# Projection weight buffering, and the attention and RWKV scratch storage resized to make room for it

A Trainium2 kernel in Tile, reviewed for correctness before it was run.

## The reference

~~~python
import jax, jax.numpy as jnp
from jax import lax
import numpy as np
D_MODEL = 1024
BATCH = 1
SEQ = 2048
DEPTH = 1
DEC_BATCH = 8
DEC_SEQ = 16
PAST_LEN = 4096
CHUNK = 64
WINDOW = 128
WIN_CHUNKS = WINDOW // CHUNK
HEAD_DIM = 64
ATT_HEADS = 8
ATT_KV_HEADS = 2
ATT_GROUP = ATT_HEADS // ATT_KV_HEADS
ATT_SCALE = HEAD_DIM ** -0.5
ROPE_THETA = 10000.0
RWKV_HEADS = 8
RWKV_N = 64
RWKV_W = RWKV_HEADS * RWKV_N
DECAY_LORA = 64
AAA_LORA = 64
GATE_LORA = 160
D_FF = 4 * D_MODEL
ATT_Q = ATT_HEADS * HEAD_DIM
ATT_KV = ATT_KV_HEADS * HEAD_DIM
ATT_COLS = ATT_Q + 2 * ATT_KV
RWKV_COLS = 3 * RWKV_W + DECAY_LORA + AAA_LORA + GATE_LORA
IN_COLS = ATT_COLS + RWKV_COLS
MIX_W = ATT_Q + RWKV_W
RWKV_SPLITS = (RWKV_W, 2 * RWKV_W, 3 * RWKV_W, 3 * RWKV_W + DECAY_LORA, 3 * RWKV_W + DECAY_LORA + AAA_LORA)
NORM_EPS = 1e-6
GN_EPS = 64e-5
kernel_name = 'hymba_swa_sink_rwkv7_stream_step'
def _rms(x, g, eps=NORM_EPS):
    xf = x.astype(jnp.float32)
    y = xf * lax.rsqrt(jnp.mean(xf * xf, axis=-1, keepdims=True) + eps)
    return (y * g.astype(jnp.float32)).astype(x.dtype)
def _rope(x, pos):
    half = HEAD_DIM // 2
    inv = ROPE_THETA ** (-jnp.arange(half, dtype=jnp.float32) / half)
    ang = pos.astype(jnp.float32)[:, None] * inv[None, :]
    cos = jnp.cos(ang)[:, None, :]
    sin = jnp.sin(ang)[:, None, :]
    xf = x.astype(jnp.float32)
    x1, x2 = xf[..., :half], xf[..., half:]
    return jnp.concatenate([x1 * cos - x2 * sin, x2 * cos + x1 * sin], axis=-1).astype(x.dtype)
def _sink_probs(s, sink):
    m = jnp.maximum(jnp.max(s, axis=-1), sink)
    p = jnp.exp(s - m[..., None])
    denom = jnp.sum(p, axis=-1) + jnp.exp(sink - m)
    return p / denom[..., None]
def _swa_prompt(q, k, v, sinks):
    B, S = q.shape[:2]
    nc = S // CHUNK
    span = (WIN_CHUNKS + 1) * CHUNK
    qb = q.reshape(B, nc, CHUNK, ATT_KV_HEADS, ATT_GROUP, HEAD_DIM)
    pad = ((0, 0), (WIN_CHUNKS * CHUNK, 0), (0, 0), (0, 0))
    kp = jnp.pad(k, pad).reshape(B, nc + WIN_CHUNKS, CHUNK, ATT_KV_HEADS, HEAD_DIM)
    vp = jnp.pad(v, pad).reshape(B, nc + WIN_CHUNKS, CHUNK, ATT_KV_HEADS, HEAD_DIM)
    kb = jnp.concatenate([kp[:, j:j + nc] for j in range(WIN_CHUNKS + 1)], axis=2)
    vb = jnp.concatenate([vp[:, j:j + nc] for j in range(WIN_CHUNKS + 1)], axis=2)
    s = jnp.einsum('bnqkgd,bnskd->bnkgqs', qb, kb, preferred_element_type=jnp.float32) * ATT_SCALE
    key_chunk = jnp.arange(nc)[:, None] + jnp.arange(span)[None, :] // CHUNK - WIN_CHUNKS
    s = jnp.where((key_chunk >= 0)[None, :, None, None, None, :], s, -jnp.inf)
    sink = sinks.reshape(ATT_KV_HEADS, ATT_GROUP)[:, :, None].astype(jnp.float32)
    pr = _sink_probs(s, sink)
    o = jnp.einsum('bnkgqs,bnskd->bnqkgd', pr.astype(vb.dtype), vb, preferred_element_type=jnp.float32)
    return o.reshape(B, S, ATT_Q).astype(q.dtype)
def _swa_sample(q, k_all, v_all, sinks):
    B, T = q.shape[:2]
    qg = q.reshape(B, T, ATT_KV_HEADS, ATT_GROUP, HEAD_DIM)
    s = jnp.einsum('btkgd,bskd->bkgts', qg, k_all, preferred_element_type=jnp.float32) * ATT_SCALE
    sink = sinks.reshape(ATT_KV_HEADS, ATT_GROUP)[:, :, None].astype(jnp.float32)
    pr = _sink_probs(s, sink)
    o = jnp.einsum('bkgts,bskd->btkgd', pr.astype(v_all.dtype), v_all, preferred_element_type=jnp.float32)
    return o.reshape(B, T, ATT_Q).astype(q.dtype)
def _wkv_scan(r, w, k, v, a, b, s0):
    def step(S, inp):
        r_t, w_t, k_t, v_t, a_t, b_t = inp
        sa = jnp.einsum('bhij,bhj->bhi', S, a_t)
        S = S * w_t[:, :, None, :] + sa[..., None] * b_t[:, :, None, :] + v_t[..., None] * k_t[:, :, None, :]
        y = jnp.einsum('bhij,bhj->bhi', S, r_t)
        return S, y
    xs = tuple(jnp.moveaxis(t, 1, 0) for t in (r, w, k, v, a, b))
    s_last, ys = lax.scan(step, s0.astype(jnp.float32), xs)
    return jnp.moveaxis(ys, 0, 1), s_last
def _rwkv(p_rw, shift_prev, wkv0, shift_mu, decay_w0, decay_w2, iclr_a0, iclr_a2, gate_g2,
          k_k, k_a, r_k, lnx_g, lnx_b):
    B, T = p_rw.shape[:2]
    f32 = jnp.float32
    prev = jnp.concatenate([shift_prev[:, None, :].astype(p_rw.dtype), p_rw[:, :-1]], axis=1)
    xs = p_rw + (prev - p_rw) * shift_mu
    r, k, v, wd, ad, gd = jnp.split(xs, RWKV_SPLITS, axis=-1)
    w = -jax.nn.softplus(-(decay_w0 + jnp.tanh(wd) @ decay_w2)) - 0.5
    a = jax.nn.sigmoid(iclr_a0 + ad @ iclr_a2)
    g = jax.nn.sigmoid(gd) @ gate_g2
    heads = lambda t: t.reshape(B, T, RWKV_HEADS, RWKV_N).astype(f32)
    kk = heads(k * k_k)
    kk = kk / jnp.maximum(jnp.sqrt(jnp.sum(kk * kk, axis=-1, keepdims=True)), 1e-12)
    k = k * (1 + (a - 1) * k_a)
    rh, kh, vh, ah = heads(r), heads(k), heads(v), heads(a)
    decay = jnp.exp(-jnp.exp(heads(w)))
    y, wkv = _wkv_scan(rh, decay, kh, vh, -kk, kk * ah, wkv0)
    mu = jnp.mean(y, axis=-1, keepdims=True)
    var = jnp.mean(jnp.square(y - mu), axis=-1, keepdims=True)
    y = ((y - mu) * lax.rsqrt(var + GN_EPS)).reshape(B, T, RWKV_W) * lnx_g.astype(f32) + lnx_b.astype(f32)
    bonus = jnp.sum(rh * kh * r_k.astype(f32), axis=-1, keepdims=True) * vh
    y = (y + bonus.reshape(B, T, RWKV_W)) * g.astype(f32)
    return y.astype(p_rw.dtype), wkv, p_rw[:, -1]
def _layer(x, pos, k_past, v_past, shift_prev, wkv0, ln1_g, w_in, q_norm_g, k_norm_g, attn_sinks,
           shift_mu, decay_w0, decay_w2, iclr_a0, iclr_a2, gate_g2, k_k, k_a, r_k, lnx_g, lnx_b,
           w_out, ln2_g, w_up, w_down):
    B, T, _ = x.shape
    h = _rms(x, ln1_g)
    p = h @ w_in
    q, k, v, p_rw = jnp.split(p, (ATT_Q, ATT_Q + ATT_KV, ATT_COLS), axis=-1)
    q = _rope(_rms(q.reshape(B, T, ATT_HEADS, HEAD_DIM), q_norm_g), pos)
    k = _rope(_rms(k.reshape(B, T, ATT_KV_HEADS, HEAD_DIM), k_norm_g), pos)
    v = v.reshape(B, T, ATT_KV_HEADS, HEAD_DIM)
    if k_past is None:
        att = _swa_prompt(q, k, v, attn_sinks)
        rows = min(WINDOW, T)
        new_k, new_v = k[:, T - rows:], v[:, T - rows:]
    else:
        k_all = jnp.concatenate([k_past.astype(k.dtype), k], axis=1)
        v_all = jnp.concatenate([v_past.astype(v.dtype), v], axis=1)
        att = _swa_sample(q, k_all, v_all, attn_sinks)
        new_k, new_v = k, v
    rw, wkv, shift_last = _rwkv(p_rw, shift_prev, wkv0, shift_mu, decay_w0, decay_w2, iclr_a0, iclr_a2,
                                gate_g2, k_k, k_a, r_k, lnx_g, lnx_b)
    x = x + jnp.concatenate([att, rw], axis=-1) @ w_out
    u = jax.nn.relu(_rms(x, ln2_g) @ w_up)
    x = x + (u * u) @ w_down
    return x, new_k, new_v, wkv, shift_last
def setup_inputs(seed: int = 0) -> dict:
    key = jax.random.key(seed)
    ks = iter(jax.random.split(key, 32))
    nrm = lambda shape, scale: jax.random.normal(next(ks), shape, jnp.float32) * scale
    L = DEPTH
    kv_rows = min(WINDOW, PAST_LEN)
    return {
        'x_prompt': nrm((BATCH, SEQ, D_MODEL), 1.0),
        'x_sample': nrm((DEC_BATCH, DEC_SEQ, D_MODEL), 1.0),
        'cache_attn_k': nrm((L, DEC_BATCH, kv_rows, ATT_KV_HEADS, HEAD_DIM), 1.0),
        'cache_attn_v': nrm((L, DEC_BATCH, kv_rows, ATT_KV_HEADS, HEAD_DIM), 1.0),
        'state_rwkv_wkv': nrm((L, DEC_BATCH, RWKV_HEADS, RWKV_N, RWKV_N), 0.3),
        'state_rwkv_shift': nrm((L, DEC_BATCH, RWKV_COLS), 1.0),
        'ln1_g': 1.0 + nrm((L, D_MODEL), 0.02),
        'w_in': nrm((L, D_MODEL, IN_COLS), D_MODEL ** -0.5),
        'q_norm_g': 1.0 + nrm((L, HEAD_DIM), 0.02),
        'k_norm_g': 1.0 + nrm((L, HEAD_DIM), 0.02),
        'attn_sinks': nrm((L, ATT_HEADS), 0.5),
        'shift_mu': jax.random.uniform(next(ks), (L, RWKV_COLS), jnp.float32),
        'decay_w0': -1.0 + nrm((L, RWKV_W), 0.5),
        'decay_w2': nrm((L, DECAY_LORA, RWKV_W), 0.5 * DECAY_LORA ** -0.5),
        'iclr_a0': nrm((L, RWKV_W), 0.3),
        'iclr_a2': nrm((L, AAA_LORA, RWKV_W), 0.5 * AAA_LORA ** -0.5),
        'gate_g2': nrm((L, GATE_LORA, RWKV_W), GATE_LORA ** -0.5),
        'k_k': 0.85 + nrm((L, RWKV_W), 0.02),
        'k_a': 1.0 + nrm((L, RWKV_W), 0.02),
        'r_k': nrm((L, RWKV_HEADS, RWKV_N), 0.1),
        'lnx_g': 1.0 + nrm((L, RWKV_W), 0.02),
        'lnx_b': nrm((L, RWKV_W), 0.02),
        'w_out': nrm((L, MIX_W, D_MODEL), MIX_W ** -0.5),
        'ln2_g': 1.0 + nrm((L, D_MODEL), 0.02),
        'w_up': nrm((L, D_MODEL, D_FF), D_MODEL ** -0.5),
        'w_down': nrm((L, D_FF, D_MODEL), D_FF ** -0.5),
    }
def reference(x_prompt, x_sample, cache_attn_k, cache_attn_v, state_rwkv_wkv, state_rwkv_shift,
              ln1_g, w_in, q_norm_g, k_norm_g, attn_sinks, shift_mu, decay_w0, decay_w2, iclr_a0, iclr_a2,
              gate_g2, k_k, k_a, r_k, lnx_g, lnx_b, w_out, ln2_g, w_up, w_down):
    Bp, Tp = x_prompt.shape[:2]
    Bs, Ts = x_sample.shape[:2]
    pos_p = jnp.arange(Tp)
    pos_s = PAST_LEN + jnp.arange(Ts)
    hp, hs = x_prompt, x_sample
    p_k, p_v, p_wkv, p_shift = [], [], [], []
    s_k, s_v, s_wkv, s_shift = [], [], [], []
    for l in range(DEPTH):
        lw = (ln1_g[l], w_in[l], q_norm_g[l], k_norm_g[l], attn_sinks[l], shift_mu[l], decay_w0[l],
              decay_w2[l], iclr_a0[l], iclr_a2[l], gate_g2[l], k_k[l], k_a[l], r_k[l], lnx_g[l], lnx_b[l],
              w_out[l], ln2_g[l], w_up[l], w_down[l])
        zero_shift = jnp.zeros((Bp, RWKV_COLS), hp.dtype)
        zero_wkv = jnp.zeros((Bp, RWKV_HEADS, RWKV_N, RWKV_N), jnp.float32)
        hp, a1, a2, a3, a4 = _layer(hp, pos_p, None, None, zero_shift, zero_wkv, *lw)
        hs, b1, b2, b3, b4 = _layer(hs, pos_s, cache_attn_k[l], cache_attn_v[l], state_rwkv_shift[l],
                                    state_rwkv_wkv[l], *lw)
        p_k.append(a1); p_v.append(a2); p_wkv.append(a3); p_shift.append(a4)
        s_k.append(b1); s_v.append(b2); s_wkv.append(b3); s_shift.append(b4)
    return (hp, hs, jnp.stack(p_k), jnp.stack(p_v), jnp.stack(p_wkv), jnp.stack(p_shift),
            jnp.stack(s_k), jnp.stack(s_v), jnp.stack(s_wkv), jnp.stack(s_shift))
_drawn_inputs = setup_inputs
def setup_inputs(seed=0):
    import zlib
    import numpy as np
    out = dict(_drawn_inputs(seed))
    spreads = {}
    factors = {'q_norm_g': 195.335,
     'attn_sinks': 200.0,
     'k_k': 200.0,
     'k_a': 2.816,
     'lnx_g': 21.335,
     'lnx_b': 22.635,
     'ln2_g': 9.598,
     'r_k': 5.211}
    for name, (base, spread) in spreads.items():
        noise = np.random.default_rng([zlib.crc32(name.encode()), seed]).standard_normal(out[name].shape)
        drawn = base * np.exp(spread * noise) if base else spread * noise
        out[name] = __import__('jax').numpy.asarray(drawn.astype(out[name].dtype))
    for name, factor in factors.items():
        out[name] = (out[name] * factor).astype(out[name].dtype)
    return out
~~~

## The kernel before

This version deadlocked:

~~~text
DeadlockException: Deadlock detected!
Tile rp_3208 (needed by I-3209, InstDMACopy from kernel.py::149) is waiting for a slot of tag 'rp' (without tag= or offset=, a tile's tag is its name) of pool 'att' (bufs=1); all of that tag's slots are held by rp_3102.
Tile wh_152 (needed by I-156, InstTensorCopy from kernel.py::94) is waiting for a slot of tag 'wh' (without tag= or offset=, a tile's tag is its name) of pool 'inp' (bufs=3); all of that tag's slots are held by wh_134, wh_140, wh_146.
Tile x_356 (needed by I-357, InstDMACopy from kernel.py::104) is waiting for a slot of tag 'x' (without tag= or offset=, a tile's tag is its name) of pool 'inp' (bufs=1); all of that tag's slots are held by x_290.
Tile acc_302 (needed by I-303, InstMatmult from kernel.py::116) is waiting for a slot of tag 'acc' (without tag= or offset=, a tile's tag is its name) of pool 'psP' (bufs=2); all of that tag's slots are held by acc_196, acc_262.
If the tiles on a line above must be live at the same time, raise bufs= for their tag or give some of them another tag.
  line 944, in kernel: with _tile.TileContext(nc, schedule_with_timeline_sim=True) as tc:
~~~

Parts that the change does not touch are left out, as marked.

~~~python
from contextlib import ExitStack
import concourse.bass as bass
import concourse.tile as tile
from concourse import mybir
from concourse._compat import with_exitstack
F32 = mybir.dt.float32
F32R = mybir.dt.float32r
BF16 = mybir.dt.bfloat16
AF = mybir.ActivationFunctionType
ALU = mybir.AluOpType
AX = mybir.AxisListType
P = 128
D = 1024
NTP = 16
SMP = 16
NT = 17
H = 8
QKV = 768
RW = 1824
INC = QKV + RW
FF = 4096
DECAY_C = 0.6065306597126334
NORM_EPS = 1e-6
GN_EPS = 64e-5
W_PIECES = [256, 256, 256] + [304] * 6
CST = 724
W_OFFS = [0, 256, 512] + [QKV + 304 * i for i in range(6)]
# ... lines 28 to 36 left out
):
    nc = tc.nc
    PS = bass.MemoryType.PSUM
# ... lines 40 to 42 left out
    dram = ctx.enter_context(tc.tile_pool(name="dram", bufs=1, space=bass.MemoryType.DRAM))
    pd = [dram.tile([P, INC], F32, name=f"pd{t}") for t in range(NT)]
    mr = [dram.tile([P, D], F32, name=f"mr{t}") for t in range(NT)]
    gconst = ctx.enter_context(tc.tile_pool(name="gconst", bufs=1))
    cs_t = gconst.tile([P, CST], F32, name="cst")
# ... lines 48 to 57 left out
    mhalf = gconst.tile([P, 16], F32, name="mhalf")
    gp.memset(mhalf, -0.5)
    def rms_rstd(pool, ss, n, scale, eps, tag):
        ms = pool.tile([P, n], F32, name=tag + "_ms", bufs=2)
        ve.tensor_scalar(out=ms, in0=ss, scalar1=scale, scalar2=eps, op0=ALU.mult, op1=ALU.add)
        rs = pool.tile([P, n], F32, name=tag + "_rs", bufs=2)
        gp.tensor_tensor(out=rs, in0=ms, in1=mhalf[:, 0:n], op=ALU.pow)
        return rs
    def evac_split(hi, lo, src):
        ac.copy(out=hi, in_=src)
        ve.tensor_tensor(out=lo, in0=src, in1=hi.bitcast(F32), op=ALU.subtract)
    def pool(stack, name, **kw):
        kw.setdefault("reuse_waits", "tile")
        return stack.enter_context(tc.tile_pool(name=name, bufs=1, **kw))
    def hd(ap):
        return ap.rearrange("p (h d) -> p h d", d=64)
    rst = ExitStack()
    psR = pool(rst, "psR", space=PS, side="right")
    con = pool(rst, "con1", side="right")
    pst_ = ExitStack()
    pcon = pool(pst_, "con0")
    ip = pool(pst_, "inp")
    psP = pool(pst_, "psP", space=PS)
    skb = pcon.tile([P, 5], F32, name="skb")
    sy.dma_start(out=skb, in_=sinks)
    nskb = pcon.tile([P, 5], F32, name="nskb")
    ve.tensor_scalar(out=nskb, in0=skb, scalar1=-1.0, scalar2=None, op0=ALU.mult)
    qgb = pcon.tile([P, 64], F32, name="qgb")
    sy.dma_start(out=qgb, in_=qg.partition_broadcast(P))
    kgb = pcon.tile([P, 64], F32, name="kgb")
    sy.dma_start(out=kgb, in_=kg.partition_broadcast(P))
    ve.tensor_scalar(out=qgb, in0=qgb, scalar1=0.125, scalar2=None, op0=ALU.mult)
    g1c = pcon.tile([P, 8], F32, name="g1c")
    sy.dma_start(out=g1c, in_=g1)
    def split_w(ws, wh, wl, src):
        sy.dma_start(out=ws, in_=src)
        ac.copy(out=wh, in_=ws)
        gp.tensor_tensor(out=wl, in0=ws, in1=wh.bitcast(F32), op=ALU.subtract)
    def evac_gain(hi, lo, src, gain):
        for k in range(4):
            ac.activation(out=hi[:, k], in_=src[:, k], func=AF.Copy, scale=gain[:, k:k + 1])
            ve.scalar_tensor_tensor(out=lo[:, k], in0=src[:, k], scalar=gain[:, k:k + 1], in1=hi[:, k].bitcast(F32),
                                    op0=ALU.mult, op1=ALU.subtract)
    hT = {}
    def norm_tile(t):
        xt = ip.tile([P, D], F32, name="x")
        sy.dma_start(out=xt, in_=x_rows(t))
        hh = ip.tile([P, 8, P], F32R, name="hh", bufs=5)
        hl = ip.tile([P, 8, P], F32R, name="hl", bufs=5)
        ss = ip.tile([P, 1], F32, name="ss", bufs=2)
        junk = ip.tile([P, 2 * 304], F32, name="ws", bufs=2).bitcast(BF16)[:, 0:D]
        ac.activation(out=junk, in_=xt, func=AF.Square, accum_out=ss)
        rs = rms_rstd(ip, ss, 1, 1.0 / D, NORM_EPS, "xr")
        ve.tensor_scalar(out=xt, in0=xt, scalar1=rs, scalar2=None, op0=ALU.mult)
        for f in range(2):
            ps = psP.tile([P, 4, P], F32, name="acc", bufs=2)
            for k in range(4):
                c0 = (f * 4 + k) * P
                pe.transpose(ps[:, k], xt[:, c0:c0 + P], ident)
            evac_gain(hh[:, f * 4:f * 4 + 4], hl[:, f * 4:f * 4 + 4], ps, g1c[:, f * 4:f * 4 + 4])
        hT[t] = (hh, hl)
    def load_piece(i):
        n = W_PIECES[i]
        out = []
        for q in range(4):
            src = wq[i, q] if i < 3 else wp[i - 3, q]
            wh = ip.tile([P, 2 * 304], F32R, name="wh", bufs=3)[:, 0:2 * n]
            wl = ip.tile([P, 2 * 304], F32R, name="wl", bufs=3)[:, 0:2 * n]
            ws = ip.tile([P, 2 * 304], F32, name="ws", bufs=2)[:, 0:2 * n]
            split_w(ws, wh, wl, src)
            out.append((wh, wl))
        return out
    def project(i, ws, t):
        n = W_PIECES[i]
        hh, hl = hT[t]
        acc = psP.tile([P, 512], F32, name="acc", bufs=2)
        for q in range(4):
            wh, wl = ws[q]
            for k in range(2):
                kk = q * 2 + k
                c = slice(k * n, (k + 1) * n)
                for m, (a, b) in enumerate(((hh, wh), (hh, wl), (hl, wh))):
                    pe.matmul(acc[:, 0:n], a[:, kk], b[:, c],
                              start=(kk == 0 and m == 0), stop=(kk == 7 and m == 2))
        ev = ip.tile([P, 304], F32, name="ev", bufs=2)
        ac.copy(out=ev[:, 0:n], in_=acc[:, 0:n])
        sy.dma_start(out=pd[t][:, W_OFFS[i]:W_OFFS[i] + n], in_=ev[:, 0:n])
    def qk_rope(t, ap):
        qk = ap.tile([P, 10, 64], F32, name="qk", bufs=1)
        sy.dma_start(out=qk, in_=pd[t][:, 0:640].rearrange("p (h d) -> p h d", d=64))
        rp = ap.tile([P, 2, 64], F32, name="rp", bufs=1)
        sy.dma_start(out=rp, in_=rope[t].rearrange("p (a d) -> p a d", a=2))
        t2 = ap.tile([P, 10, 64], F32, name="t2", bufs=1)
        ac.activation(out=t2, in_=qk, func=AF.Square)
        ss = ap.tile([P, 10], F32, name="qss", bufs=1)
        ve.tensor_reduce(out=ss, in_=t2, axis=AX.X, op=ALU.add)
        rs = rms_rstd(ap, ss, 10, 1.0 / 64, NORM_EPS, "qr")
        ve.tensor_tensor(out=qk, in0=qk, in1=rs.unsqueeze(2).broadcast_to([P, 10, 64]), op=ALU.mult)
        gp.tensor_tensor(out=qk[:, 0:8], in0=qk[:, 0:8], in1=qgb.unsqueeze(1).broadcast_to([P, 8, 64]), op=ALU.mult)
        gp.tensor_tensor(out=qk[:, 8:10], in0=qk[:, 8:10], in1=kgb.unsqueeze(1).broadcast_to([P, 2, 64]), op=ALU.mult)
        for a in range(2):
            o, i = slice(32 * a, 32 * a + 32), slice(32 - 32 * a, 64 - 32 * a)
            ve.tensor_tensor(out=t2[:, :, o], in0=qk[:, :, i],
                             in1=rp[:, 1, o].unsqueeze(1).broadcast_to([P, 10, 32]), op=ALU.mult)
        ve.tensor_tensor(out=qk, in0=qk, in1=rp[:, 0].unsqueeze(1).broadcast_to([P, 10, 64]), op=ALU.mult)
        ve.tensor_tensor(out=qk, in0=qk, in1=t2, op=ALU.add)
        return qk
    att_state = {}
    def att_tile(t, ap):
        qk = qk_rope(t, ap)
        qkf = qk.rearrange("p h d -> p (h d)")
        if t == NTP - 1:
            sy.dma_start(out=prompt_k, in_=qkf[:, 512:640])
            sy.dma_start(out=prompt_v, in_=pd[t][:, 640:768])
        psq = psP.tile([P, 4, P], F32, name="att", bufs=2)
        for g in range(4):
            pe.transpose(psq[:, g], qkf[:, g * P:(g + 1) * P], ident)
        qT = ap.tile([P, 2, 4, 64], F32, name="qT", bufs=1)
        ac.copy(out=qT.rearrange("p c g x -> p g c x"), in_=psq.rearrange("p g (c x) -> p g c x", c=2))
        psk = psP.tile([P, 4, P], F32, name="att", bufs=2)
        pe.transpose(psk[:, 0], qkf[:, 512:640], ident)
        kw = ap.tile([P, 2 * P], F32, name="kw", bufs=2)
        ac.copy(out=kw[:, P:2 * P], in_=psk[:, 0])
        vx = ap.tile([P, 3, P], F32, name="vx", bufs=2)
        sy.dma_start(out=vx[:, 0], in_=pd[t][:, 640:768])
        sy.dma_start(out=vx[64:128, 1], in_=pd[t][0:64, 640:768])
        sy.dma_start(out=vx[0:64, 2], in_=pd[t][64:128, 640:768])
        vprev = None
        if t > 0:
            kprev, vprev = att_state["kw"], att_state["vx"]
            gp.tensor_copy(out=kw[:, 0:P], in_=kprev[:, P:2 * P])
            sy.dma_start(out=vx[0:64, 1], in_=pd[t - 1][64:128, 640:768])
        att_state["kw"], att_state["vx"] = kw, vx
        O = ap.tile([P, 2, 2, 2, 64], F32, name="O", bufs=1)
        for par in range(2):
            if t == 0:
                k0, nk = P, 64 * (par + 1)
            else:
                k0, nk = 64 * par, 192
            na = nk if nk <= 128 else 128
            if t == 0:
                vb = [(0, na, vx[0:na, 0])]
            else:
                vb = [(0, 128, vprev[:, 0] if par == 0 else vx[:, 1]),
                      (128, 64, vx[0:64, 0] if par == 0 else vx[0:64, 2])]
            nmx = ap.tile([P, 4], F32, name="nmx", bufs=2)
            pss = []
            for kv in range(2):
                ps = psP.tile([P, 2, 256], F32, name="att", bufs=2)
                pss.append(ps)
                hk = slice(64 * kv, 64 * kv + 64)
                for gpi in range(2):
                    pe.matmul(ps[:, gpi, 0:nk],
                              qT[hk, par, 2 * gpi:2 * gpi + 2].rearrange("p g x -> p (g x)"),
                              kw[hk, k0:k0 + nk], start=True, stop=True)
                ve.tensor_reduce(out=nmx[:, 2 * kv:2 * kv + 2], in_=ps[:, :, 0:nk], axis=AX.X, op=ALU.max)
            ve.scalar_tensor_tensor(out=nmx, in0=nmx, scalar=-1.0, in1=nskb[:, 0:4], op0=ALU.mult, op1=ALU.min)
            pr = ap.tile([P, 4, 192], F32, name="pr", bufs=1)
            den = ap.tile([P, 4], F32, name="den", bufs=2)
            for j in range(4):
                ac.activation(out=pr[:, j, 0:nk], in_=pss[j // 2][:, j % 2, 0:nk], func=AF.Exp,
                              bias=nmx[:, j:j + 1], scale=1.0, accum_out=den[:, j:j + 1])
            es = ap.tile([P, 4], F32, name="es", bufs=2)
            ve.tensor_tensor(out=es, in0=skb[:, 0:4], in1=nmx, op=ALU.add)
            ac.activation(out=es, in_=es, func=AF.Exp)
            ve.tensor_tensor(out=den, in0=den, in1=es, op=ALU.add)
            ve.reciprocal(out=den, in_=den)
            PT = ap.tile([P, 2, 4, P], F32, name="PT", bufs=1)
            for bi, (c0, kn, vv) in enumerate(vb):
                pst = psP.tile([P, 4, P], F32, name="att", bufs=2)
                for j in range(4):
                    pe.transpose(pst[0:kn, j], pr[:, j, c0:c0 + kn], ident)
                if bi == 0:
                    ac.copy(out=PT[0:kn, bi], in_=pst[0:kn])
                else:
                    ve.tensor_copy(out=PT[0:kn, bi], in_=pst[0:kn])
            po = psP.tile([P, 512], F32, name="att", bufs=2)[:, 0:256].rearrange("p (j d) -> p j d", j=4)
            for j in range(4):
                kv = j // 2
                for bi, (c0, kn, vv) in enumerate(vb):
                    pe.matmul(po[:, j], PT[0:kn, bi, j], vv[:, kv * 64:kv * 64 + 64],
                              start=(bi == 0), stop=(bi == len(vb) - 1))
            for hf in range(2):
                q = slice(64 * hf, 64 * hf + 64)
                ve.tensor_tensor(
                    out=O[64 * par:64 * par + 64, :, :, hf],
                    in0=po[q].rearrange("p (kv g) d -> p kv g d", kv=2),
                    in1=den[q].rearrange("p (kv g) -> p kv g", kv=2).unsqueeze(3).broadcast_to([64, 2, 2, 64]),
                    op=ALU.mult)
        sy.dma_start(out=mr[t][:, 0:512], in_=O.rearrange("p a b c d -> p (a b c d)"))
    def att_sample(sp):
        ap = sp
        t = SMP
        qk = qk_rope(t, ap)
        qkf = qk.rearrange("p h d -> p (h d)")
        sy.dma_start(out=sample_k, in_=qkf[:, 512:640])
        sy.dma_start(out=sample_v, in_=pd[t][:, 640:768])
        psq = psP.tile([P, 4, P], F32, name="att", bufs=2)
        for g in range(4):
            pe.transpose(psq[:, g], qkf[:, g * P:(g + 1) * P], ident)
        qT = sp.tile([P, 8, 4, 16], F32, name="sqT")
        ac.copy(out=qT.rearrange("p s g x -> p g s x"), in_=psq.rearrange("p g (s x) -> p g s x", s=8))
        psk = psP.tile([P, 4, P], F32, name="att", bufs=2)
        pe.transpose(psk[:, 0], qkf[:, 512:640], ident)
        kT = sp.tile([P, P], F32, name="skT")
        ac.copy(out=kT, in_=psk[:, 0])
        vn = sp.tile([P, 8, P], F32, name="svn")
        for s in range(8):
            sy.dma_start(out=vn[0:16, s], in_=pd[t][16 * s:16 * s + 16, 640:768])
        o = sp.tile([P, 8, 64], F32, name="so_att")
        for s in range(8):
            ck = sp.tile([P, P], F32, name="ck", bufs=2)
            cv = sp.tile([P, P], F32, name="cv", bufs=2)
            sy.dma_start(out=ck, in_=cache_k[s])
            sy.dma_start(out=cv, in_=cache_v[s])
            pck = psP.tile([P, 4, P], F32, name="att", bufs=2)
            pe.transpose(pck[:, 0], ck, ident)
            kc = sp.tile([P, 144], F32, name="kc", bufs=2)
            ac.copy(out=kc[:, 0:128], in_=pck[:, 0])
            gp.tensor_copy(out=kc[:, 128:144], in_=kT[:, 16 * s:16 * s + 16])
            ps = psP.tile([P, 512], F32, name="att", bufs=2)
            for kv in range(2):
                hk = slice(64 * kv, 64 * kv + 64)
                pe.matmul(ps[hk, 0:144], qT[hk, s].rearrange("p g x -> p (g x)"), kc[hk], start=True, stop=True)
            nm = sp.tile([P, 1], F32, name="snm", bufs=2)
            ve.tensor_reduce(out=nm, in_=ps[:, 0:144], axis=AX.X, op=ALU.max)
            ve.scalar_tensor_tensor(out=nm, in0=nm, scalar=-1.0, in1=nskb[:, 4:5], op0=ALU.mult, op1=ALU.min)
            pr = sp.tile([P, 144], F32, name="spr", bufs=2)
            den = sp.tile([P, 1], F32, name="sden", bufs=2)
            ac.activation(out=pr, in_=ps[:, 0:144], func=AF.Exp, bias=nm, scale=1.0, accum_out=den)
            es = sp.tile([P, 1], F32, name="ses", bufs=2)
            ve.tensor_tensor(out=es, in0=skb[:, 4:5], in1=nm, op=ALU.add)
            ac.activation(out=es, in_=es, func=AF.Exp)
            ve.tensor_tensor(out=den, in0=den, in1=es, op=ALU.add)
            ve.reciprocal(out=den, in_=den)
            pst = psP.tile([P, 4, P], F32, name="att", bufs=2)
            pe.transpose(pst[:, 0], pr[:, 0:128], ident)
            pe.transpose(pst[0:16, 1], pr[:, 128:144], ident)
            PT = sp.tile([P, 2, P], F32, name="sPT", bufs=2)
            ac.copy(out=PT[:, 0], in_=pst[:, 0])
            ve.tensor_copy(out=PT[0:16, 1], in_=pst[0:16, 1])
            po = psP.tile([P, 512], F32, name="att", bufs=2)
            for kv in range(2):
                hk = slice(64 * kv, 64 * kv + 64)
                pe.matmul(po[hk, 0:64], PT[:, 0, hk], cv[:, hk], start=True, stop=False)
                pe.matmul(po[hk, 0:64], PT[0:16, 1, hk], vn[0:16, s, hk], start=False, stop=True)
            ve.tensor_scalar(out=o[:, s], in0=po[:, 0:64], scalar1=den, scalar2=None, op0=ALU.mult)
        for j in range(8):
            sy.dma_start(out=mr[t][:, 64 * j:64 * j + 64].rearrange("(s t) d -> t s d", s=8),
                         in_=o[16 * j:16 * j + 16])
    rwc = {}
    def rw_constants():
        def bcast(v, n, name):
            tl = con.tile([P, n], F32, name=name)
            sy.dma_start(out=tl, in_=v.partition_broadcast(P))
            return tl
        mub = bcast(mu, RW, "mub")
        kkb = bcast(kkv, 512, "kkb")
        ka2 = bcast(kav, 512, "ka2")
        rkb = bcast(rkv, 512, "rkb")
        ve.tensor_scalar(out=ka2, in0=ka2, scalar1=0.5, scalar2=None, op0=ALU.mult)
        lngb = bcast(lng, 512, "lngb")
        lnbb = bcast(lnb, 512, "lnbb")
        Wt = con.tile([P, 512], F32, name="Wt")
        sy.dma_start(out=Wt[0:65], in_=wt)
        At = con.tile([P, 512], F32, name="At")
        sy.dma_start(out=At[0:65], in_=at)
        G2 = con.tile([P, 512], F32, name="G2")
        sy.dma_start(out=G2, in_=gg2)
        sy.dma_start(out=Wt[96:128], in_=gg2b)
        LW = con.tile([P, P], F32, name="LW")
        LA = con.tile([P, P], F32, name="LA")
        gp.memset(LW[64:65], 1.0)
        gp.memset(LA[64:65], 1.0)
        E3 = con.tile([P, 512], F32, name="E3")
        gp.memset(E3, 1.0)
        so = [con.tile([P, 16, 64], F32, name=f"so{i}") for i in range(2)]
        for i in range(2):
            gp.memset(so[i], 0.0)
        EX = con.tile([P, 272], F32, name="EX")
        gp.memset(EX, 0.0)
        WS = con.tile([P, 544], F32, name="WS")
        gp.memset(WS, 0.0)
        rwc.update(locals())
    def rw_prep(t, rp):
        mub, kkb, ka2, rkb = (rwc["mub"], rwc["kkb"], rwc["ka2"], rwc["rkb"])
        Wt, At, G2, LW, LA, E3 = (rwc[n] for n in ("Wt", "At", "G2", "LW", "LA", "E3"))
        smp = t == SMP
        z = 1 if smp else 0
        xs = rp.tile([P, 2048], F32, name="xs")[:, 0:RW]
        if smp:
            for s in range(8):
                sy.dma_start(out=xs[16 * s:16 * s + 1], in_=st_shift[s:s + 1])
                sy.dma_start(out=xs[16 * s + 1:16 * s + 16], in_=pd[t][16 * s:16 * s + 15, QKV:INC])
        else:
            sy.dma_start(out=xs[1:128], in_=pd[t][0:127, QKV:INC])
            if t == 0:
                gp.memset(xs[0:1], 0.0)
            else:
                sy.dma_start(out=xs[0:1], in_=pd[t - 1][127:128, QKV:INC])
        for c0, c1 in ((1536, RW), (512, 1024), (0, 512), (1024, 1536)):
            c = slice(c0, c1)
            pc = rp.tile([P, 512], F32, name="pc", bufs=2)[:, 0:c1 - c0]
            sy.dma_start(out=pc, in_=pd[t][:, QKV + c0:QKV + c1])
            gp.tensor_tensor(out=xs[:, c], in0=xs[:, c], in1=pc, op=ALU.subtract)
            ve.tensor_tensor(out=xs[:, c], in0=xs[:, c], in1=mub[:, c], op=ALU.mult)
            ve.tensor_tensor(out=xs[:, c], in0=xs[:, c], in1=pc, op=ALU.add)
        xr, xk, xv = xs[:, 0:512], xs[:, 512:1024], xs[:, 1024:1536]
        def t512(name, bufs=1):
            return rp.tile([P, 512], F32, name=name, bufs=bufs)
        def tmp():
            return t512("tm", 2)
        ps = psR.tile([P, 4, P], F32, name="rk", bufs=2)
        pe.transpose(ps[:, 0], xs[:, 1536:1664], ident)
        pe.transpose(ps[:, 1], xs[:, 1664:1792], ident)
        pe.transpose(ps[0:32, 2], xs[:, 1792:1824], ident)
        LG = rp.tile([P, 2, P], F32, name="LG")
        ac.activation(out=LW[0:64], in_=ps[0:64, 0], func=AF.Tanh)
        ac.activation(out=LG[:, 0], in_=ps[:, 1], func=AF.Tanh, scale=0.5)
        ac.activation(out=LG[96:128, 1], in_=ps[0:32, 2], func=AF.Tanh, scale=0.5)
        ac.copy(out=LA[0:64], in_=ps[64:128, 0])
        ve.tensor_scalar(out=LG[:, 0], in0=LG[:, 0], scalar1=0.5, scalar2=0.5, op0=ALU.mult, op1=ALU.add)
        ve.tensor_scalar(out=LG[96:128, 1], in0=LG[96:128, 1], scalar1=0.5, scalar2=0.5, op0=ALU.mult, op1=ALU.add)
        zw = psR.tile([P, 512], F32, name="rk", bufs=2)
        pe.matmul(zw, LW[0:65], Wt[0:65], start=True, stop=True)
        th = tmp()
        ac.activation(out=th, in_=zw, func=AF.Tanh, scale=0.5)
        za = psR.tile([P, 512], F32, name="rk", bufs=2)
        pe.matmul(za, LA[0:65], At[0:65], start=True, stop=True)
        ta = t512("ta")
        ac.activation(out=ta, in_=za, func=AF.Tanh, scale=0.5)
        cs = psR.tile([P, 512], F32, name="rk", bufs=2)
        pe.matmul(cs, tri[z], th, start=True, stop=True)
        E1, E2 = t512("E1"), t512("E2")
        ac.activation(out=E1, in_=cs, func=AF.Exp, scale=-0.5 * DECAY_C, bias=bias_m[z])
        ac.activation(out=E2, in_=cs, func=AF.Exp, scale=0.5 * DECAY_C, bias=bias_p[z])
        if smp:
            gp.memset(E3, 1.0)
            for s in range(8):
                sy.dma_start(out=E3[16 * s + 1:16 * s + 16], in_=E1[16 * s:16 * s + 15])
        else:
            sy.dma_start(out=E3[1:64], in_=E1[0:63])
            sy.dma_start(out=E3[65:128], in_=E1[64:127])
        pg = psR.tile([P, 512], F32, name="rk", bufs=2)
        pe.matmul(pg, LG[:, 0], G2, start=True, stop=False)
        pe.matmul(pg, LG[96:128, 1], Wt[96:128], start=False, stop=True)
        gs = t512("gs")
        ac.copy(out=gs, in_=pg)
        kk = t512("kk")
        tm = tmp()
        gp.tensor_tensor(out=kk, in0=xk, in1=kkb, op=ALU.mult)
        ac.activation(out=tm, in_=kk, func=AF.Square)
        s8 = rp.tile([P, 8], F32, name="s8", bufs=2)
        ve.tensor_reduce(out=s8, in_=hd(tm), axis=AX.X, op=ALU.add)
        ve.tensor_scalar(out=s8, in0=s8, scalar1=1e-24, scalar2=None, op0=ALU.max)
        gp.tensor_tensor(out=s8, in0=s8, in1=mhalf[:, 0:8], op=ALU.pow)
        ve.tensor_tensor(out=hd(kk), in0=hd(kk), in1=s8.unsqueeze(2).broadcast_to([P, 8, 64]), op=ALU.mult)
        tm = tmp()
        ve.scalar_tensor_tensor(out=tm, in0=ta, scalar=-1.0, in1=ka2, op0=ALU.add, op1=ALU.mult)
        ve.scalar_tensor_tensor(out=xk, in0=tm, scalar=1.0, in1=xk, op0=ALU.add, op1=ALU.mult)
        tm = tmp()
        gp.tensor_tensor(out=tm, in0=xr, in1=rkb, op=ALU.mult)
        ve.tensor_tensor(out=tm, in0=tm, in1=xk, op=ALU.mult)
        b8 = rp.tile([P, 8], F32, name="b8", bufs=2)
        ve.tensor_reduce(out=b8, in_=hd(tm), axis=AX.X, op=ALU.add)
        bv = t512("bv")
        gp.tensor_tensor(out=hd(bv), in0=hd(xv), in1=b8.unsqueeze(2).broadcast_to([P, 8, 64]), op=ALU.mult)
        gp.tensor_tensor(out=bv, in0=bv, in1=rwc["lnbb"], op=ALU.add)
        ne = 8 if smp else 2
        pl = psR.tile([P, 4, P], F32, name="rk", bufs=2)
        for r in range(4):
            pe.matmul(pl[:, r, 0:ne], E1[:, r * P:(r + 1) * P], ends[z], start=True, stop=True)
        lam = rp.tile([P, ne, 4], F32, name="lam", bufs=2)
# ... lines 431 to 437 left out
        art = rp.tile([P, 2, 4, 2, 64], F32, name="art", bufs=2)
        bkt = rp.tile([P, 1024], F32, name="t4").rearrange("p (c r w x) -> p c r w x", c=2, r=4, w=2)
        for dst, w, src in ((art, 0, al), (bkt, 0, kk), (bkt, 1, E2), (art, 1, E1)):
            ps = psR.tile([P, 4, P], F32, name="rk", bufs=2)
# ... lines 442 to 445 left out
        ma = rp.tile([P, 16, 64], F32, name="ma", bufs=2)
        m1 = rp.tile([P, 16, 64], F32, name="m1", bufs=2)
        for par in range(2):
            for e in range(2):
                ps = psR.tile([P, 4, 2, 64], F32, name="rk", bufs=2)
# ... lines 451 to 459 left out
        bk = rp.tile([P, 2, 8, 64], F32, name="bk")
        uv = rp.tile([P, 2, 8, 64], F32, name="uv")
# ... lines 462 to 467 left out
    def solve(ma, so, full, rp):
        EX, WS = rwc["EX"], rwc["WS"]
# ... lines 470 to 478 left out
        WT = rp.tile([P, 1024], F32, name="t4")
# ... lines 480 to 506 left out
        for c in range(2):
            sc = so[:, 8 * c:8 * c + 8]
            mc = ma[:, 8 * c:8 * c + 8]
            def product(*terms):
                ps = psR.tile([P, 8, 64], F32, name="sv")
# ... lines 512 to 515 left out
            t4 = rp.tile([P, 1024], F32, name="t4").rearrange("p (a h x) -> p a h x", a=2, h=8)
# ... lines 517 to 521 left out
            zz = rp.tile([P, 8, 64], F32, name="X", bufs=2)
# ... lines 523 to 526 left out
    def chunk_xu(par, pr, rp, extra):
        uv, ma, so = pr["uv"], pr["ma"], pr["so"]
        px = psR.tile([P, 8, 64], F32, name="ch")
        for h in range(8):
# ... lines 531 to 536 left out
        X = rp.tile([P, 8, 64], F32, name="X", bufs=2)
        ac.copy(out=X[64:128], in_=px[64:128])
        pu = psR.tile([P, 8, 64], F32, name="ch")
# ... lines 540 to 542 left out
    def put_state(ST, dst, rp):
        ps = psR.tile([P, 4, P], F32, name="ch")
        for r in range(4):
            pe.transpose(ps[0:64, r], ST(r), ident)
        sv = rp.tile([P, 512], F32, name="X", bufs=2)
        ac.copy(out=sv[0:64], in_=ps[0:64].rearrange("p r x -> p (r x)"))
        sy.dma_start(out=dst.rearrange("h v k -> v h k"), in_=sv[0:64].rearrange("p (h k) -> p h k", h=8))
    def chain_chunk(t, par, pr, STB, y, rp):
        first = t == 0 and par == 0
        ST, Sn = STB[par], STB[1 - par]
        art, m1, bk, uv, lam = pr["art"], pr["m1"], pr["bk"], pr["uv"], pr["lam"]
        def srow(r):
            return ST[:, r].rearrange("p e v -> p (e v)")
        extra = [] if first else [(lambda r: art[:, par, r, 0], srow)]
        chunk_xu(par, pr, rp, extra)
        po = psR.tile([P, 8, 64], F32, name="ch")
        for h in range(8):
# ... lines 560 to 572 left out
    def finish(t, y, pr, rp):
        s8 = rp.tile([P, 8], F32, name="gs8", bufs=2)
# ... lines 575 to 577 left out
        sq = psR.tile([P, 512], F32, name="ch")
        yf = y.rearrange("p h d -> p (h d)")
        ac.activation(out=sq, in_=yf, func=AF.Square)
        v8 = rp.tile([P, 8], F32, name="gv8", bufs=2)
# ... lines 582 to 584 left out
        gp.tensor_tensor(out=yf, in0=yf, in1=rwc["lngb"], op=ALU.mult)
        ve.tensor_tensor(out=yf, in0=yf, in1=pr["bv"], op=ALU.add)
        ve.tensor_tensor(out=yf, in0=yf, in1=pr["gs"], op=ALU.mult)
        sy.dma_start(out=mr[t][:, 512:1024], in_=yf)
    def rw_tile(t, rp, STB):
        pr = rw_prep(t, rp)
        pr["so"] = rwc["so"][t % 2]
        solve(pr["ma"], pr["so"], True, rp)
        y = rp.tile([P, 8, 64], F32, name="yw")
        for par in range(2):
            chain_chunk(t, par, pr, STB, y, rp)
        finish(t, y, pr, rp)
        if t == NTP - 1:
            Sf = rp.tile([P, 512], F32, name="tm", bufs=2)[:, 0:256].rearrange("p (r v) -> p r v", r=4)
# ... lines 599 to 601 left out
    def rw_sample(rp):
        t = SMP
        pr = rw_prep(t, rp)
        pr["so"] = rwc["so"][0]
        solve(pr["ma"], pr["so"], False, rp)
        art, m1, bk, uv, lam = pr["art"], pr["m1"], pr["bk"], pr["uv"], pr["lam"]
        y = rp.tile([P, 8, 64], F32, name="yw")
        def rows(h):
            return slice(64 * (h % 2), 64 * (h % 2) + 64)
        for par in range(2):
            ST = rp.tile([P, 2048], F32, name="xs").rearrange("p (r s e v) -> p r s e v", r=4, s=4, e=2)
            gp.memset(ST, 0.0)
            def masked(w):
                am = rp.tile([P, 1024], F32, name="t4").rearrange("p (r s x) -> p r s x", r=4, s=4)
# ... lines 616 to 620 left out
            for s in range(4):
                s0 = rp.tile([P, 512], F32, name="X", bufs=2)
                sy.dma_start(out=s0[0:64].rearrange("p (h k) -> p h k", h=8),
                             in_=st_wkv[par * 4 + s].rearrange("h v k -> v h k"))
                ps = psR.tile([P, 8, 64], F32, name="ch")
# ... lines 626 to 630 left out
            extra = [((lambda r, s=s: am[:, r, s]),
                      (lambda r, s=s: ST[:, r, s].rearrange("p e v -> p (e v)"))) for s in range(4)]
            chunk_xu(par, pr, rp, extra)
            am2 = masked(1)
            py = psR.tile([P, 8, 64], F32, name="ch")
# ... lines 636 to 644 left out
            Sn = rp.tile([P, 1024], F32, name="t4").rearrange("p (r s x) -> p r s x", r=4, s=4)
            for r2 in range(2):
                pS = psR.tile([P, 2, 4, 64], F32, name="ch")
                for h in range(4 * r2, 4 * r2 + 4):
                    um = rp.tile([P, 4, 64], F32, name="tm", bufs=2)
# ... lines 650 to 660 left out
            for s in range(4):
                put_state(lambda r, s=s: Sn[:, r, s], sample_wkv[par * 4 + s], rp)
        finish(t, y, pr, rp)
    rwst = ExitStack()
    rp = pool(rwst, "rw", side="right")
    STB = [rp.tile([P, 4, 2, 64], F32, name=f"STB{i}") for i in range(2)]
# ... lines 667 to 704 left out
    g2c = cp.tile([P, 8], F32, name="g2c")
    sy.dma_start(out=g2c, in_=g2)
    def load_w(src):
        wh = cp.tile([P, 1024], F32R, name="wh", bufs=3)
        wl = cp.tile([P, 1024], F32R, name="wl", bufs=3)
        ws = cp.tile([P, 1024], F32, name="ws", bufs=2)
        split_w(ws, wh, wl, src)
        return wh, wl
    def bank():
        return psC.tile([P, 512], F32, name="ffn", bufs=4)
    class Group:
        def __init__(self, tiles, pl, nt, op):
            self.tiles, self.n, self.pl, self.w, self.nt, self.op = tiles, len(tiles) * P, pl, nt * P, nt, op
            w = nt * P
            self.hh = pl.tile([P, 8, w], F32R, name="ghh")
            self.hl = pl.tile([P, 8, w], F32R, name="ghl")
# ... lines 721 to 723 left out
        def bank(self):
            return self.op.tile([P, 512], F32, name="op", bufs=4) if self.op else bank()
# ... lines 726 to 728 left out
        def transposed(self, t, src, gain=None):
            c = self.col(t)
            for f in range(2):
                ps = self.bank().rearrange("p (k x) -> p k x", k=4)
                for k in range(4):
                    c0 = (f * 4 + k) * P
                    pe.transpose(ps[:, k], src[:, c0:c0 + P], ident)
                if gain is None:
                    evac_split(self.hh[:, f * 4:f * 4 + 4, c], self.hl[:, f * 4:f * 4 + 4, c], ps)
                    continue
                evac_gain(self.hh[:, f * 4:f * 4 + 4, c], self.hl[:, f * 4:f * 4 + 4, c], ps, gain[:, f * 4:f * 4 + 4])
        def mix(self, t):
            yt = self.pl.tile([P, D], F32, name="y", bufs=self.nt)
            sy.dma_start(out=yt, in_=x_rows(t))
            self.y[t] = yt
            m = cp.tile([P, D], F32, name="mrt", bufs=2)
            sy.dma_start(out=m, in_=mr[t])
            return lambda: self.transposed(t, m)
        def norm(self, t):
            h2 = cp.tile([P, D], F32, name="mrt", bufs=2)
            ss = cp.tile([P, 1], F32, name="ss2", bufs=2)
# ... lines 750 to 753 left out
        def out_proj(self, n):
            nt = len(self.tiles)
            pss = [self.bank() for _ in range((nt + 1) // 2)]
            for kh in range(2):
                wh, wl = load_w(wout[n, kh])
                for j, t in enumerate(self.tiles):
                    o = 256 * (j % 2)
                    for k in range(4):
                        kk = kh * 4 + k
                        c = slice(k * 256, k * 256 + 256)
                        for m, (a, w) in enumerate(((self.hh, wh), (self.hh, wl), (self.hl, wh))):
                            pe.matmul(pss[j // 2][:, o:o + 256], a[:, kk, self.col(t)], w[:, c],
                                      start=(kk == 0 and m == 0 and j % 2 == 0), stop=(kk == 7 and m == 2),
# ... lines 767 to 786 left out
        def up(self, i):
            wh, wl = load_w(wup[i])
            sh = self.pl.tile([P, self.w], F32R, name="sh", bufs=3)
            sl = self.pl.tile([P, self.w], F32R, name="sl", bufs=3)
            for c in self.cols:
                n = c.stop - c.start
                ps = bank()[:, 0:n]
                for kk in range(8):
                    wc = slice(kk * P, kk * P + P)
                    for m, (a, w) in enumerate(((self.hh, wh), (self.hl, wh), (self.hh, wl))):
                        pe.matmul(ps, w[:, wc], a[:, kk, c], start=(kk == 0 and m == 0), stop=(kk == 7 and m == 2))
                tq = cp.tile([P, 512], F32, name="tq")[:, 0:n]
# ... lines 799 to 803 left out
        def down(self, b, ss):
            for n in range(2):
                wh, wl = load_w(wdn[b, n])
                c = slice(n * 512, n * 512 + 512)
                for t in self.tiles:
                    tc_ = self.col(t)
                    ps = bank()
                    for f in range(2):
                        sh, sl = ss[f]
                        fc = slice(f * 512, f * 512 + 512)
                        for m, (a, w) in enumerate(((sh, wh), (sh, wl), (sl, wh))):
                            pe.matmul(ps, a[:, tc_], w[:, fc], start=(f == 0 and m == 0), stop=(f == 1 and m == 2))
                    yt = self.y[t]
# ... lines 817 to 854 left out
_INS = ['x_prompt', 'x_sample', 'cache_k', 'cache_v', 'st_wkv', 'st_shift',
        'g1', 'wq', 'wp', 'qg', 'kg', 'sinks', 'mu', 'wt', 'at', 'gg2', 'gg2b', 'kkv', 'kav', 'rkv', 'lng', 'lnb',
        'wout', 'g2', 'wup', 'wdn', 'rope', 'cst']
_OUTS = [((2048, 1024), 'float32'), ((128, 1024), 'float32'),
         ((128, 128), 'float32'), ((128, 128), 'float32'), ((8, 64, 64), 'float32'), ((1, 1824), 'float32'),
         ((128, 128), 'float32'), ((128, 128), 'float32'), ((8, 8, 64, 64), 'float32'), ((8, 1824), 'float32')]
_SHAPES = [(1, 2048, 1024), (8, 16, 1024), (1, 1, 128, 2, 64), (1, 1, 128, 2, 64), (1, 1, 8, 64, 64), (1, 1, 1824),
           (1, 8, 16, 2, 64), (1, 8, 16, 2, 64), (1, 8, 8, 64, 64), (1, 8, 1824)]
def _constants():
    import numpy as np
    inv = (10000.0 ** (-np.arange(32, dtype=np.float64) / 32)).astype(np.float32)
    pos = np.concatenate([np.arange(2048), np.tile(4096 + np.arange(16), 8)]).astype(np.float32)
# ... lines 867 to 889 left out
def _layout(inp):
# ... lines 891 to 897 left out
    d['st_wkv'] = a['state_rwkv_wkv'].reshape(8, 8, 64, 64)
    d['st_shift'] = a['state_rwkv_shift'].reshape(8, RW)
    d['g1'] = a['ln1_g'].reshape(8, P).T
    w = a['w_in'].reshape(D, INC)
# ... lines 902 to 910 left out
    d['sinks'] = np.concatenate([s4, s1], axis=1)
    d['mu'] = a['shift_mu'].reshape(RW)
    d['wt'] = np.concatenate([a['decay_w2'].reshape(64, 512), a['decay_w0'].reshape(1, 512)])
    d['at'] = np.concatenate([a['iclr_a2'].reshape(64, 512), a['iclr_a0'].reshape(1, 512)])
# ... lines 915 to 927 left out
def kernel(**inputs):
# ... lines 929 to 936 left out
    for name in _INS:
        a = _np.ascontiguousarray(laid[name])
        arrays[f"in_{name}_dram"] = a
        args.append(nc.dram_tensor(f"in_{name}_dram", a.shape, _mybir.dt.from_np(a.dtype), kind="ExternalInput").ap())
    for i, (shape, dtype) in enumerate(_OUTS):
        dt = _mybir.dt.from_np(_np.dtype(dtype))
        args.append(nc.dram_tensor(f"out_{i}_dram", shape, dt, kind="ExternalOutput").ap())
# ... lines 944 to 948 left out
~~~

## The change

The projection phase keeps all four hi/lo weight quarters of a column piece on chip while every token tile of a group passes over them, so `wh` and `wl` get four slots each. The bytes for this come from two places. The rope scratch `t2` shares storage with a buffer that is dead at that time (`pr` in the prompt tiles, `svn` in the sample tile). The token-shift staging buffer `pc` walks the 1824 RWKV columns in four equal blocks of 456 instead of blocks of up to 512.

~~~diff
--- before.py
+++ after.py
@@ -120,10 +120,10 @@
         n = W_PIECES[i]
         out = []
         for q in range(4):
             src = wq[i, q] if i < 3 else wp[i - 3, q]
-            wh = ip.tile([P, 2 * 304], F32R, name="wh", bufs=3)[:, 0:2 * n]
-            wl = ip.tile([P, 2 * 304], F32R, name="wl", bufs=3)[:, 0:2 * n]
+            wh = ip.tile([P, 2 * 304], F32R, name="wh", bufs=4)[:, 0:2 * n]
+            wl = ip.tile([P, 2 * 304], F32R, name="wl", bufs=4)[:, 0:2 * n]
             ws = ip.tile([P, 2 * 304], F32, name="ws", bufs=2)[:, 0:2 * n]
             split_w(ws, wh, wl, src)
             out.append((wh, wl))
         return out
@@ -141,14 +141,14 @@
                               start=(kk == 0 and m == 0), stop=(kk == 7 and m == 2))
         ev = ip.tile([P, 304], F32, name="ev", bufs=2)
         ac.copy(out=ev[:, 0:n], in_=acc[:, 0:n])
         sy.dma_start(out=pd[t][:, W_OFFS[i]:W_OFFS[i] + n], in_=ev[:, 0:n])
-    def qk_rope(t, ap):
+    def qk_rope(t, ap, tag, size):
         qk = ap.tile([P, 10, 64], F32, name="qk", bufs=1)
         sy.dma_start(out=qk, in_=pd[t][:, 0:640].rearrange("p (h d) -> p h d", d=64))
         rp = ap.tile([P, 2, 64], F32, name="rp", bufs=1)
         sy.dma_start(out=rp, in_=rope[t].rearrange("p (a d) -> p a d", a=2))
-        t2 = ap.tile([P, 10, 64], F32, name="t2", bufs=1)
+        t2 = ap.tile([P, size], F32, name=tag, bufs=1)[:, 0:640].rearrange("p (h d) -> p h d", d=64)
         ac.activation(out=t2, in_=qk, func=AF.Square)
         ss = ap.tile([P, 10], F32, name="qss", bufs=1)
         ve.tensor_reduce(out=ss, in_=t2, axis=AX.X, op=ALU.add)
         rs = rms_rstd(ap, ss, 10, 1.0 / 64, NORM_EPS, "qr")
@@ -163,9 +163,9 @@
         ve.tensor_tensor(out=qk, in0=qk, in1=t2, op=ALU.add)
         return qk
     att_state = {}
     def att_tile(t, ap):
-        qk = qk_rope(t, ap)
+        qk = qk_rope(t, ap, "pr", 768)
         qkf = qk.rearrange("p h d -> p (h d)")
         if t == NTP - 1:
             sy.dma_start(out=prompt_k, in_=qkf[:, 512:640])
             sy.dma_start(out=prompt_v, in_=pd[t][:, 640:768])
@@ -247,9 +247,9 @@
         sy.dma_start(out=mr[t][:, 0:512], in_=O.rearrange("p a b c d -> p (a b c d)"))
     def att_sample(sp):
         ap = sp
         t = SMP
-        qk = qk_rope(t, ap)
+        qk = qk_rope(t, ap, "svn", 1024)
         qkf = qk.rearrange("p h d -> p (h d)")
         sy.dma_start(out=sample_k, in_=qkf[:, 512:640])
         sy.dma_start(out=sample_v, in_=pd[t][:, 640:768])
         psq = psP.tile([P, 4, P], F32, name="att", bufs=2)
@@ -354,11 +354,11 @@
             if t == 0:
                 gp.memset(xs[0:1], 0.0)
             else:
                 sy.dma_start(out=xs[0:1], in_=pd[t - 1][127:128, QKV:INC])
-        for c0, c1 in ((1536, RW), (512, 1024), (0, 512), (1024, 1536)):
+        for c0, c1 in ((1368, RW), (456, 912), (0, 456), (912, 1368)):
             c = slice(c0, c1)
-            pc = rp.tile([P, 512], F32, name="pc", bufs=2)[:, 0:c1 - c0]
+            pc = rp.tile([P, 456], F32, name="pc", bufs=2)
             sy.dma_start(out=pc, in_=pd[t][:, QKV + c0:QKV + c1])
             gp.tensor_tensor(out=xs[:, c], in0=xs[:, c], in1=pc, op=ALU.subtract)
             ve.tensor_tensor(out=xs[:, c], in0=xs[:, c], in1=mub[:, c], op=ALU.mult)
             ve.tensor_tensor(out=xs[:, c], in0=xs[:, c], in1=pc, op=ALU.add)
~~~

## The check

The check is the build for the chip, then a run in the instruction-level simulator with its race detector on. The run must end, and the outputs must be finite and agree with the reference within bounds. The ways it can end:

A. it passes
B. a data race: two accesses to the same memory (SBUF, PSUM or DRAM) that nothing orders, a PSUM bank conflict among them
C. a semaphore race: a wait that different increments can meet, or an increment or clear that is not ordered with a wait and can change what the wait sees
D. deadlock or hang: instructions wait on each other for ever, whether the build finds the cycle, the simulator stops, or the run times out
E. NaN or inf turns up in an output or on the way
F. wrong values: finite, but they differ from the reference by more than the check allows
G. a read of memory that was never written or still holds another tile's data, or an access out of bounds
H. the build refuses the kernel: no space, an operand or instruction that the hardware rules do not allow, or a check of the builder such as low-precision accumulation
I. the chip stops the program with an error

## The review, before the run

**The old deadlock.** `load_piece` fills four `(wh, wl)` pairs, and every `project(i, ws, t)` reads all four. The first pair is therefore free only after the last tile of the group.
- With three slots the fourth `wh` (wh_152) could never be written.
- The reported ids fit this. Loads fill 134–157, then norm (38 ids) and project (28 ids) alternate. acc_196 and acc_262 are two projections stuck on quarter 3, acc_302 is the next norm's PSUM tile, and x_356 waits behind it.
- rp_3208 is attention tile 1 behind tile 0, whose `qk` load waits for `pd`. All four report lines have one root.
- Four slots hold exactly one piece. The next piece's first `wh` waits for the last tile's matmuls on quarter 0, which need nothing from the next piece.

**`ws`, bufs=2.** It is shared by weight staging and the norm's `junk`. `junk` frees after its Square, and `ws` frees after the copy and the subtract. Neither waits on a later tile of the tag.

**`hh`/`hl`, bufs=5.** These suffice for groups of at most five tiles. The group loop is not shown. A sixth tile would close a new cycle through piece 1.

**`t2` in tag `pr`, bufs=1.**
- The order of first writes is t2(t), pr(t, par 0), pr(t, par 1), t2(t+1).
- The last reader of t2 is `ve.tensor_tensor(out=qk, in0=qk, in1=t2, op=ALU.add)`. The scores need that `qk`, so pr never holds the slot while t2 is needed.
- t2(t+1) waits for the transposes of pr(t, 1), which do not need tile t+1. This costs overlap and makes no cycle.
- Sizes agree: 768 = 4·192, and the view uses 640.

**`t2` in tag `svn`.** 1024 = 8·128, and both uses have one slot. `vn` is first written after `qk_rope` in program order, so its DMA waits for t2's release. Only `vn[0:16]` is written and only `vn[0:16, s, hk]` is read.

**`pc`.** The blocks 1368–1824, 456–912, 0–456 and 912–1368 cover 0–1824 once. Each is 456 wide, so the whole `pc` is written before it is read. The arithmetic per element is unchanged. `xk` (512–1024) now spans two blocks, and the access tracking orders both.

**PSUM.** `acc` 2 + `att` 2 + `rk` 2 + `sv` 1 + `ch` 1 is eight banks, as before. In `att`, for t > 0, the first `pst` takes the bank of the first score tile after its two Exps, and `po` takes the bank of that `pst` after its copy to `PT`. No cycle.

**SBUF space, the least trusted place.** The change adds 2·2432 = 4864 bytes per partition and returns 2560 (`t2`) + 448 (`pc`), a net gain of 1856. Visible tiles padded to 32 bytes:

| pool | bytes |
|---|---|
| gconst | 2976 |
| con0 | 608 |
| con1 | 38208 |
| inp | 72000 |
| att | 19968 |
| rw | about 76992 |
| total | about 210750 |

The Trainium skill's SBUF page gives about 208 KiB usable, so about 2,100 bytes remain for hidden tiles. If `al` in `rw_prep` is its own 2048-byte tile, next to nothing is left. In that case `t2` alone would not have sufficed and the 448 bytes of `pc` are just what is needed, which suggests the figures were counted. The sample pool comes to about 18.7 KB, below `att`, provided it follows `att` rather than living beside it.

**Races.** There is no manual synchronisation in the shown code. The new sharing goes through slot release, and the `pd` and `mr` round trips are tracked DRAM tiles.

**Numerics.** Values are unchanged by this edit. The three-term hi/lo products keep precision, and softmax subtracts the maximum with the sink included.

**What remains.** The earlier version never ran past scheduling, so a second deadlock or a latent value fault in the unshown group loop or `solve` cannot be excluded.

A 0.68, B 0.02, C 0.01, D 0.09, E 0.01, F 0.05, G 0.02, H 0.11, I 0.01

Forecast: A.

## The result

The version passed the check.

## Why

**`wh` and `wl`.** The earlier run decides the main point. Each quarter in `load_piece` takes six ids (three tiles, three instructions), so wh_134, wh_140, wh_146 and wh_152 are the four quarters of one piece.

The three holders precede the waiter wh_152 in code. The matmuls that would release them come later, in `project`, and each projection also reads the fourth quarter. A norm takes 38 ids and a projection 28. From id 158 on, acc_196 and acc_262 are therefore the projections of the first two tiles, x_290 and acc_302 belong to the third tile's norm, and x_356 to the fourth's.

So both `acc` slots were held by projections that needed wh_152. The third norm could not transpose, and its projection, another reader of the held quarters, could not follow.

With `bufs=4` a whole piece fits. The next piece's first `wh` then waits for the earlier piece's matmuls on quarter 0, which need nothing from the next piece. Raising `wh` alone would have left the fourth `wl` behind the same projections (not run).

**The `rp` line was a consequence.** For t = 0, `qk_rope` takes 19 ids, the part up to `O` 16, the two `par` trips 35 each, and the store one. That makes 106, which is 3208 − 3102. A tile with 0 < t < 15 takes 128, and tile 15, with its two extra stores, takes 130. So rp_3102 is tile 0's and rp_3208 is tile 1's. Tile 0's rope table was loaded, but its readers need `qk`, which comes from `pd`, and the projections that write its columns are queued behind the stuck ones. `rp` still has one slot, and the passing run shows that this suffices.

**`t2` in tag `pr`.** Its last read is `ve.tensor_tensor(out=qk, in0=qk, in1=t2, op=ALU.add)`. Everything that produces `pr` needs that `qk`, so the slot is free in time. The next tile's `t2` waits for the transposes of the last `pr`, which need nothing from the next tile.

**`t2` in tag `svn`.** `vn` is written after `qk_rope` in code. Had its loads stood above `qk_rope`, `vn` would hold the only slot until its matmuls. Those need the scores, the scores need `qk`, and `qk` needs the later `t2`: a cycle (not run).

**`pc`.** The blocks 0–456, 456–912, 912–1368 and 1368–1824 cover 1824 columns once. The update of `xs` is in place, so an overlap would apply the mix twice, and a gap would leave the previous token's value there. Either gives finite wrong values (not run). The transposes of columns from 1536 on need only the block that is processed first. `xr`, `xk` and `xv` each span two blocks, and the tracked accesses order their readers after both.

**Space.** The extra slots cost 4864 bytes per partition, and 2560 + 448 come back. The build accepted the result.

**Not settled.** No run with four slots and without the `t2` and `pc` changes is shown. The exact space left is not shown. The group loop is left out above, so the number of tiles per group is open. The pass shows only that five `hh`/`hl` slots are enough for it.

## On a chip

Nothing shown ran on a chip. The Trainium skill's page "ScalarE: Activation LUTs" reports measured `exp` errors of up to 165 ULP, and whether the simulator models those tables is not shown, so the agreement of `Exp` and `Tanh` results on silicon stays open. Timing is open too, including what the single `pr` and `svn` slots cost in overlap.

## The review in hindsight

The review was right. The deciding step was to read the four deadlock lines as one root and to see that the change removes it: "Four slots hold exactly one piece. The next piece's first `wh` waits for the last tile's matmuls on quarter 0, which need nothing from the next piece." It tied the ids to code with the counts 38 and 28, then checked both new tag sharings for a cycle in code order.

One step was stated without its count: "rp_3208 is attention tile 1 behind tile 0". The distance of 106 ids fits only t = 0 and settles it. This mattered because `rp` keeps one slot, and a real lifetime conflict there would have survived the change.

The space sum was an estimate with hidden tiles. The review named it as the least trusted place, and the build closed it. Its inference that the savings "were counted" remains unproved.

## What to carry to other kernels

When a loop appends tiles to a list that a later loop reads as a whole several times, check that every tag that the entries share has at least as many slots as the list has entries; with fewer, a tile late in the list waits for the last pass over an early one. In a deadlock report with several lines, count ids to find the line whose holders are released only by work behind the waiter; the other lines may be consequences that need no change. When a scratch tile moves into another tag that has one slot, check that the last reader of each tile in the tag does not depend on a tile of that tag written later.
